# A change to a kernel

A Trainium2 kernel in raw Bass. Each change is traced through the code before it is run; then its result is given, and at the end why.

## The inputs

From the reference program:

~~~python
D_MODEL = 1024
BATCH = 1
SEQ = 512
DEPTH = 1
CHUNK = 64
SB_BLOCK = 128
SB_HEADS = 8
SB_HEAD_DIM = 64
SB_WIDTH = SB_HEADS * SB_HEAD_DIM
RET_HEADS = 8
RET_QK_DIM = 64
RET_V_DIM = 128
RET_QK_WIDTH = RET_HEADS * RET_QK_DIM
RET_V_WIDTH = RET_HEADS * RET_V_DIM
IN_COLS = 3 * SB_WIDTH + 2 * RET_QK_WIDTH + 2 * RET_V_WIDTH
N_BRANCHES = 2
ROPE_BASE = 10000.0
N_GROUPS = 4
EXPERTS_PER_GROUP = 4
N_EXPERTS = N_GROUPS * EXPERTS_PER_GROUP
TOP_K_IN_GROUP = 2
D_FF_EXPERT = 512
EPS = 1e-6
HEAD_DIM = 64
MIX_WIDTH = D_MODEL
N_HEADS_A = (MIX_WIDTH // 2) // HEAD_DIM
N_HEADS_B = (MIX_WIDTH // 2) // HEAD_DIM
D_NOPE = HEAD_DIM
D_ROPE = HEAD_DIM // 2
KV_RANK = 2 * HEAD_DIM
V_DIM = HEAD_DIM
IDX_HEADS = 8
IDX_DIM = HEAD_DIM
TOPK_MAX = 256
Q_BLOCK = 128
DILATED_PATTERNS = ((128, 1), (512, 4), (2048, 16))
CROSS_HEADS = 4
CROSS_HEAD_DIM = D_MODEL // CROSS_HEADS
MEM_TOKENS = 256
D_FF = 4 * D_MODEL
ROPE_THETA = 10000.0
NORM_EPS = 1e-6
_drawn_inputs = setup_inputs
def setup_inputs(seed=0):
    out = dict(first_inputs(seed))
    for name, value in second_inputs(seed + 1).items():
        if name != "x":
            out[name + "_2"] = value
    return out
def setup_inputs(seed=0):
    import zlib
    import numpy as np
    out = dict(_drawn_inputs(seed))
    spreads = {}
    factors = {'b_gate': 3.686,
     'ret_norm_g': 3.066,
     'b_group_router': 3.861,
     'b_expert_router': 4.508,
     'norm_mix_g_2': 3.004,
     'kv_norm_g_2': 8.0,
     'norm_cross_g_2': 8.0,
     'norm_mem_g_2': 8.0,
     'norm_mlp_g_2': 9.664,
     'norm_final_g_2': 7.425}
    for name, (base, spread) in spreads.items():
        noise = np.random.default_rng([zlib.crc32(name.encode()), seed]).standard_normal(out[name].shape)
        drawn = base * np.exp(spread * noise) if base else spread * noise
        out[name] = __import__('jax').numpy.asarray(drawn.astype(out[name].dtype))
    for name, factor in factors.items():
        out[name] = (out[name] * factor).astype(out[name].dtype)
    return out
~~~

## The kernel

This version passes the check below. Parts that the changes do not touch are left out, as marked.

~~~python
import numpy as np
import concourse.bass as bass
from concourse import mybir
F32 = mybir.dt.float32
FR = mybir.dt.float32r
I32 = mybir.dt.int32
U32 = mybir.dt.uint32
ACT = mybir.ActivationFunctionType
ALU = mybir.AluOpType
AX = mybir.AxisListType
P = 128
D = 1024
S = 512
KT = D // P
TB = S // P
HEADS = 8
HD = 64
RV = 128
NG, NE = 4, 16
NR = NG + NE
# ... lines 21 to 26 left out
EPS = 1e-6
BIG = 1e30
CHUNK_COLS = 2048
RING = 2
# ... lines 31 to 34 left out
SEG = {512: 0, 384: 512, 128: 896, 256: 1024}
SPAN = 1280
COLS = {}
# ... lines 38 to 40 left out
    COLS[_name] = _at
    _at += _n
N_COLS = _at
# ... lines 44 to 51 left out
FIRST_CHUNK, FIRST_TILE = {}, {}
_c = _t = 0
for _name, _n in LAYERS:
    FIRST_CHUNK[_name], FIRST_TILE[_name] = _c, _t
# ... lines 56 to 59 left out
def build(nc, d):
    BASE = 16512
    def at(name, kb, shape, dt=F32):
        return nc.alloc_sbuf_tensor_at(name, shape, dt, offset=BASE + int(kb * 1024))
    def sem(name):
        return nc.alloc_semaphore(name)
# ... lines 66 to 68 left out
    x_hi = at("x_hi", 48, [P, KT, S], FR)
    x_lo = at("x_lo", 64, [P, KT, S], FR)
    y_hi = at("y_hi", 80, [P, KT, S], FR)
    y_lo = at("y_lo", 96, [P, KT, S], FR)
    res = at("res", 112, [P, KT, S])
    ident = at("ident", 128, [P, P])
    neg_tri = at("neg_tri", 128.5, [P, P])
    neg_ones = at("neg_ones", 129, [P, P])
    ones = at("ones", 129.5, [P, P])
    before = at("before", 130, [P, P])
    cos64 = at("cos64", 130.5, [P, S])
    sin64 = at("sin64", 132.5, [P, S])
    cos32 = at("cos32", 134.5, [P, S])
    sin32 = at("sin32", 136.5, [P, S])
    cols = at("cols", 138.5, [P, N_COLS])
    def col(name, i=0):
        return cols[:, COLS[name] + i:COLS[name] + i + 1]
    psum = nc.alloc_psum_tensor("psum", [P, 8, 512], F32)
# ... lines 87 to 90 left out
    tile_done = sem("tile_done")
    bank_free = sem("bank_free")
    consts_landed = sem("consts_landed")
    def load_chunk(sp, c, i=0):
        if isinstance(c, int) and c >= N_CHUNKS:
            return
        if c >= RING:
            sp.wait_ge(lo_ready, c - 1 + RING * i)
        sp.dma_start(raw[c % RING][:, :], d["w_dense"][c + RING * i]).then_inc(raw_landed[c % RING], 16)
    def split_hi(act, c, tiles_before, i=0, ti=0):
        if c >= N_CHUNKS:
            return
        if c >= RING:
            act.wait_ge(tile_done, tiles_before + ti)
        act.wait_ge(raw_landed[c % RING], 16 * (c // RING + 1) + 16 * i)
        act.activation(w_hi[c % RING][:, :], raw[c % RING][:, :], ACT.Copy).then_inc(hi_ready, 1)
    def split_lo(pool, c, i=0):
        if c >= N_CHUNKS:
            return
        pool.wait_ge(hi_ready, c + 1 + RING * i)
        pool.tensor_tensor(w_lo[c % RING][:, :], raw[c % RING][:, :], w_hi[c % RING][:, :].bitcast(F32),
                           ALU.subtract).then_inc(lo_ready, 1)
# ... lines 113 to 123 left out
    def dense_sync(sp, name, after=None):
# ... lines 125 to 132 left out
    def dense_pool(pool, name, after=None):
# ... lines 134 to 141 left out
    def dense_act(act, name, evac=None, hooks=None, ahead=True):
        n, k = turns(name)
        c0, t0, per = FIRST_CHUNK[name], FIRST_TILE[name], per_chunk(name)
        if evac and t0:
            act.wait_ge(bank_free, t0 + 4)
        def body(i):
            for b in range(k):
                for m in range(per if evac else 0):
                    j = per * b + m
                    act.wait_ge(tile_done, t0 + 1 + j + k * per * i)
                    act.wait_ge(consts_landed, N_CONSTS)
                    evac(act, i, j, (t0 + j) % 4)
                if ahead or i < n - 1:
                    split_hi(act, c0 + 2 + b, t0 + per * (b + 1), i, k * per * i)
                if hooks and k * i + b in hooks:
                    hooks[k * i + b]()
        if hooks or not ahead:
            for i in range(n):
                body(i)
        else:
            loop(act, n, body)
# ... lines 163 to 178 left out
        def wait_split(self, pe, n):
            pe.wait_ge(self.done, self.first + n)
# ... lines 181 to 237 left out
        def wait_split(self, eng, n=KT):
            eng.wait_ge(n_low, self.s + n)
# ... lines 240 to 255 left out
        def warm_up(self, act):
            act.activation(warm[:, :], col("eps"), ACT.Sqrt)
# ... lines 258 to 265 left out
        def act_split(self, act):
            if self.hi is not None:
                for kt in range(KT):
                    act.wait_ge(n_scaled, KT * self.a + kt + 1)
                    act.activation(self.hi[:, kt, :], self.y[kt % 3][:, :], ACT.Copy).then_inc(n_high, 1)
# ... lines 271 to 287 left out
        def vector_split(self, dve, ready=None):
            if ready:
                ready()
            else:
                dve.wait_ge(n_inverted, self.u + 1)
            def low(kt):
                dve.wait_ge(n_high, self.s + kt + 1)
                dve.tensor_tensor(self.lo[:, kt, :], self.y[kt % 3][:, :], self.hi[:, kt, :].bitcast(F32),
                                  ALU.subtract).then_inc(n_low, 1)
            for kt in range(KT):
                if self.hi is not None and kt >= 3:
                    dve.wait_ge(n_low, self.s + kt - 2)
                y = self.y[kt % 3][:, :] if self.hi is not None else self.out[:, kt, :]
                dve.scalar_tensor_tensor(out=y, in0=self.x[:, kt, :], scalar=self.gain_of(kt), in1=self.rstd[:, :],
                                         op0=ALU.mult, op1=ALU.mult).then_inc(n_scaled, 1)
                if self.hi is not None and kt >= 1:
                    low(kt - 1)
            if self.hi is not None:
                low(KT - 1)
# ... lines 307 to 321 left out
    def link(dve, ins):
        steps["dve"] += 1
        ins.then_inc(dve_step, 1)
        dve.wait_ge(dve_step, steps["dve"])
# ... lines 326 to 406 left out
    Z = [flat[:, 1536 * b:1536 * b + SPAN] for b in range(2)]
# ... lines 408 to 458 left out
        def low(p):
            dve.wait_ge(y_high, p + 1)
            dve.tensor_tensor(y_lo[:, p, :], psum[:, 6 + p % 2, :], y_hi[:, p, :].bitcast(F32), ALU.subtract)\
               .then_inc(y_low, 1)
# ... lines 463 to 556 left out
        def move(self, sp, name, out, q, heads=4):
# ... lines 558 to 647 left out
    def retention_vector(dve):
        def decayed(h):
# ... lines 650 to 653 left out
            for j in range(TB):
                o, n = span(j)
                ins = dve.tensor_tensor(prod[h % 2][:, o:o + n], Z[h % 2][:, o:o + n], dec[h % 2][:, 0:n], ALU.mult)
# ... lines 657 to 694 left out
    norm2 = Norm("norm2", res, "ffn", 184, deferred=True)
# ... lines 696 to 710 left out
    def mix_scalar(act):
# ... lines 712 to 727 left out
        dense_act(act, "gate_ret", lambda e, i, j, bank: e.activation(
            gate2[:, bass.ds(4 * i + j, 1), :], psum[:, bank:bank + 1, :], ACT.Sigmoid,
            bias=cols[:, bass.ds(4 * i + j + COLS["bgate"] + KT, 1)]).then_inc(bank_free, 1))
# ... lines 731 to 782 left out
    expert_rows = nc.dram_tensor("expert_rows", [2 * S + P, D], F32).ap()
# ... lines 784 to 788 left out
    gates2 = at("expert_gates", 139.75, [P, 2, TB])
# ... lines 790 to 841 left out
    def wide(ap, shape, axis):
        return ap.unsqueeze(axis).to_broadcast(shape)
# ... lines 844 to 909 left out
    def route_scalar(act):
        def rows(q):
            for half in range(2):
# ... lines 913 to 915 left out
                act.activation(hn_tok[q % 2][:, half * 512:(half + 1) * 512], psum[:, 4 + half, :], ACT.Copy,
                               scale=tok_rstd[:, q:q + 1]).then_inc(tr_read, 1)
# ... lines 918 to 939 left out
    def route_vector(dve):
# ... lines 941 to 951 left out
        for q in range(TB):
            ins = dve.scalar_tensor_tensor(out=lg[:, q, :], in0=psum[:, 6, q * NR:(q + 1) * NR],
# ... lines 954 to 963 left out
        for q in range(TB):
            ins = dve.tensor_tensor(ml4[:, q], ml4[:, q], wide(gpen[:, q, :], [P, NG, 4], 2), ALU.add)
        link(dve, ins)
        first_best(ml[:, :, :], best[:, 0, :], eeq, eord, etop, eoh[:, 0], ranks[:, NG:NG + NE], NE)
        link(dve, dve.scalar_tensor_tensor(out=ml[:, :, :], in0=eoh[:, 0], scalar=-2 * BIG, in1=ml[:, :, :],
                                           op0=ALU.mult, op1=ALU.add))
# ... lines 970 to 975 left out
        for k in range(2):
            ins = dve.tensor_tensor(pick[:, k], psum[:, 6, 0:TB * NE].rearrange("p (q e) -> p q e", e=NE),
                                    eoh[:, k], ALU.mult)
        link(dve, ins)
        for k in range(2):
            ins = dve.tensor_reduce(rank[:, k, :], pick[:, k], AX.X, ALU.add)
# ... lines 982 to 987 left out
        link(dve, dve.scalar_tensor_tensor(out=slot[:, :, :], in0=w1[:, :, :], scalar=-float(P),
                                           in1=rank[:, :, :], op0=ALU.mult, op1=ALU.add))
# ... lines 990 to 994 left out
        for v in range(TB):
            ins = dve.tensor_tensor(list_hot[:, :, v, :], tagged[:, :, :, :].rearrange("p k q e -> p (k q) e"),
# ... lines 997 to 1032 left out
    with nc.Block() as block:
        @block.sync
        def _(sp):
            norm_qkv_sync(sp)
            gate_sync(sp)
            retention_sync(sp)
            mix_sync(sp)
            route_sync(sp)
        @block.gpsimd
        def _(pool):
            norm_qkv_gpsimd(pool)
            sticks_gpsimd(pool)
            gate_gpsimd(pool)
            mix_gpsimd(pool)
            route_gpsimd(pool)
        @block.scalar
        def _(act):
            norm_qkv_scalar(act)
            sticks_scalar(act)
            gate_scalar(act)
            retention_scalar(act)
            mix_scalar(act)
            route_scalar(act)
        @block.vector
        def _(dve):
            norm_qkv_vector(dve)
            sticks_vector(dve)
            gate_vector(dve)
            retention_vector(dve)
            mix_vector(dve)
            route_vector(dve)
        @block.tensor
        def _(pe):
            norm_qkv_tensor(pe)
            sticks_tensor(pe)
            gate_tensor(pe)
            retention_tensor(pe)
            mix_tensor(pe)
            route_tensor(pe)
# ... lines 1072 to 1096 left out
    with nc.Block() as block:
        @block.sync
        def _(sp):
            sp.wait_ge(kv_moved, 32)
            sp.wait_ge(credits, 1)
            def body(n, i, r):
                for s in range(MOE_AHEAD, MOE_RING):
                    sp.wait_ge(moe_used, MOE_RING * n + s + 1)
                    sp.dma_start(ring[s][:, :], d["w_moe"][bass.ds(i, 1), s - MOE_AHEAD].rearrange("a p n -> p (a n)"))\
                      .then_inc(moe_landed[s // 2], 16)
                for s in range(MOE_AHEAD):
                    sp.wait_ge(moe_used, MOE_RING * n + MOE_RING + s + 1)
                    sp.dma_start(ring[s][:, :], d["w_moe_ahead"][bass.ds(i, 1), s].rearrange("a p n -> p (a n)"))\
                      .then_inc(moe_landed[s // 2], 16)
            n_rounds = expert_loop(sp, body)
            for s in range(MOE_AHEAD // 2):
                sp.wait_ge(moe_landed[s], n_rounds * (32 * PAIRS) + 32)
                sp.sem_inc(wait_seen, 1)
        @block.gpsimd
        def _(pool):
            def body(n, i, r):
                for b in range(2):
                    pool.wait_ge(tr[1], 2 * n + b + 3)
                    pool.sem_inc(wait_seen, 1)
                    gather(pool, n + 2, b)
                    pool.tensor_copy(row_col[b][:, :], list_rows[:, bass.ds(2 * n + b, 1)]).then_inc(col_done, 1)
                    pool.wait_ge(col_done, 4 * n + 2 * b + 8)
                    pool.wait_ge(yy_read, 4 * n + 2 * b + 4)
                    pool.sem_inc(wait_seen, 1)
                    pool.indirect_dma_start(
                        out=expert_rows, in_=yo[b][:, :], in_offset=None,
                        out_offset=bass.IndirectOffsetOnAxis(ap=row_col[b][:, :].bitcast(U32), axis=0),
                        bounds_check=2 * S - 1, oob_is_err=False)\
                        .then_inc(y_stored[b], 16)
                for b in range(2):
                    pool.wait_ge(y_stored[b], 16 * n + 16)
                    pool.sem_inc(y_free, 1)
            for b in range(2):
                pool.wait_ge(tr[1], b + 1)
                pool.sem_inc(wait_seen, 1)
                gather(pool, 1, b)
            n_rounds = expert_loop(pool, body)
            for b in range(2):
                pool.wait_ge(xg_landed[b], n_rounds * (16 * PAIRS) + 32)
                pool.sem_inc(wait_seen, 1)
        @block.tensor
        def _(pe):
# ... lines 1144 to 1203 left out
        def _(act):
            def split_chunk(n, s):
                act.wait_ge(moe_landed[s // 2], 32 * n + 32)
                act.wait_ge(moe_used, MOE_RING * n + MOE_RING - MOE_HI + s + 1)
                act.activation(ring_hi[s % MOE_HI][:, :], ring[s][:, :], ACT.Copy).then_inc(moe_high, 1)
            def rows_high(n, b):
                for half in range(2):
                    act.wait_ge(tr[half], 2 * n + b + 1)
                    act.activation(xt_hi[b][:, 4 * half:4 * half + 4, :].rearrange("p k n -> p (k n)"),
                                   psum[:, 6 + half, :], ACT.Copy).then_inc(tr_high, 1)
# ... lines 1214 to 1257 left out
        def _(dve):
            def low_chunk(n, s):
                dve.wait_ge(moe_high, MOE_RING * n + s + 1)
                dve.tensor_tensor(ring_lo[s][:, :], ring[s][:, :], ring_hi[s % MOE_HI][:, :].bitcast(F32),
                                  ALU.subtract).then_inc(moe_low, 1)
            def rows_low(n, b):
                for half in range(2):
                    dve.wait_ge(tr_high, 4 * n + 2 * b + half + 1)
                    dve.tensor_tensor(xt_lo[b][:, 4 * half:4 * half + 4, :].rearrange("p k n -> p (k n)"),
                                      psum[:, 6 + half, :],
                                      xt_hi[b][:, 4 * half:4 * half + 4, :].rearrange("p k n -> p (k n)").bitcast(F32),
                                      ALU.subtract).then_inc(tr_ev[half], 1)
# ... lines 1270 to 1273 left out
            def hidden_low(n, b):
                dve.wait_ge(ht_high, 2 * n + b + 1)
                dve.tensor_tensor(hidt_lo[b][:, :, :].rearrange("p k n -> p (k n)"), psum[:, 2 * b, :],
                                  hidt_hi[b][:, :, :].rearrange("p k n -> p (k n)").bitcast(F32), ALU.subtract)\
# ... lines 1278 to 1303 left out
    yrow = [[at(f"yrow{k}{q}", 144 + 4 * (4 * k + q), [P, D]) for q in range(TB)] for k in range(2)]
    ysum = at("ysum", 176, [P, TB, D])
# ... lines 1306 to 1408 stand in the diff
    c_kv = at("c_kv", 90, [P, S])
    c_tok = at("c_tok", 94, [P, TB, P])
    bias = at("kept_bias", 178, [P, SPAN])
    q_b = at("q_b", 183, [P, 4, S])
    k_b = at("k_b", 191, [P, 4, S])
    v_b = at("v_b", 199, [P, TB, S])
    w_eff = at("w_eff", 207, [P, TB, HEADS])
    top8 = at("top8", 207.25, [P, 8])
# ... lines 1417 to 1423 stand in the diff
    wi = at("wi", 197, [P, S])
# ... lines 1425 to 1430 stand in the diff
            "in", "kv_norm_steps", "latents_t",
            "latents_t_read", "q_lat", "q_lat_read", "index", "index_relu", "index_added", "index_masked", "residual",
            "wi_read", "wi_turned", "wi_ready", "keys_rotated", "keys_moved"))
    INDEX = [(qt, h, SEG[P * (qt + 1)], P * (qt + 1)) for qt in range(1, TB) for h in range(HEADS)]
# ... lines 1435 to 1440 stand in the diff
        o = SEG[P]
        sp.dma_start(bias[:, o:o + P], d["causal"][:, o:o + P]).then_inc(proj_in, 16)
        load_chunk(sp, KEYS_C + 4)
        load_chunk(sp, KEYS_C + 5)
# ... lines 1445 to 1447 left out
        for name in names:
            to = {"q_idx": q_i, "q_b": q_b, "k_b": k_b}.get(name)
            if name == "q_rope":
                dense_sync(sp, name, after=lambda b: rot2.move_narrow(sp, name, q_a))
            else:
                if name == "q_b":
                    sp.wait_ge(ql_read, HEADS + 1)
# ... lines 1455 to 1465 stand in the diff
            for rows, odd in ((slice(96, 128), 0), (slice(32, 64), 1)):
                heads = t[rows, :, :].rearrange("p (k c) n -> p k c n", c=2)[:, :, odd]
                pool.memset(heads, 0.0).then_inc(fills, 1)
# ... lines 1469 to 1474 stand in the diff
            pool.affine_select(out=bias[:, o:o + P], in_=bias[:, o:o + P], compare_op=ALU.is_ge, fill=-BIG,
                               base=0, pattern=[[-1, P]], channel_multiplier=1).then_inc(li_masked, 1)
        for name in ("q_rope", "q_b", "k_b"):
# ... lines 1478 to 1487 stand in the diff
        split_hi(act, KEYS_C + 2, KEYS_T + 2)
        split_hi(act, KEYS_C + 3, KEYS_T + 3)
        dense_act(act, "q_idx")
# ... lines 1491 to 1502 stand in the diff
            if u >= 2:
                act.wait_ge(li_added, u - 1)
            act.activation(relu[u % 2][:, 0:n], psum[:, 4 + u % 4, 0:n], ACT.Relu).then_inc(li_relu, 1)
        act.wait_ge(ct_done, 1)
        act.activation(c_tok[:, :, :].rearrange("p q c -> p (q c)"), psum[:, 7, :], ACT.Copy).then_inc(ct_read, 1)
        for h in range(HEADS):
            r = HD * (h % 2)
            act.wait_ge(ql_done, h + 1)
            act.activation(k_a[r:r + HD, h, :], psum[r:r + HD, 4 + h % 4, :], ACT.Copy).then_inc(ql_read, 1)
        dense_act(act, "q_rope")
        act.wait_ge(k_moved, 32)
        for src, r, odd in ((k_both, HD, 0), (k_r, 0, 1)):
            for h in range(odd, HEADS, 2):
                ins = act.activation(k_a[r:r + 32, h, :], src[r:r + 32, :], ACT.Copy)
        ins.then_inc(ql_read, 1)
# ... lines 1518 to 1537 stand in the diff
                                     op0=ALU.mult, op1=ALU.mult).then_inc(x1_done, 1)
        dve.wait_ge(kv_steps, KV_ROOTED)
        dve.reciprocal(kv_rstd[:, :], kv_rms[:, :]).then_inc(kv_steps, 1)
# ... lines 1541 to 1546 stand in the diff
            if h == 0:
                dve.tensor_scalar(bias[:, o:o + n], relu[u % 2][:, 0:n], w_eff[:, qt, h:h + 1], None, ALU.mult)\
                   .then_inc(li_added, 1)
            else:
                dve.wait_ge(li_added, u)
                dve.scalar_tensor_tensor(out=bias[:, o:o + n], in0=relu[u % 2][:, 0:n],
                                         scalar=w_eff[:, qt, h:h + 1], in1=bias[:, o:o + n],
                                         op0=ALU.mult, op1=ALU.add).then_inc(li_added, 1)
        def keep_eight(qt):
            o, n = SEG[P * (qt + 1)], P * (qt + 1)
            link(dve, dve.max(top8[:, :], bias[:, o:o + n]))
            link(dve, dve.match_replace(bias[:, o:o + n], top8[:, :], bias[:, o:o + n], -3e38))
        rounds8 = [qt for qt in range(1, TB) for _ in range(TOPK // 8)]
        turns8 = [(12, lambda: rot2.vector(dve, "q_rope", 1, cos=cos32, sin=sin32)),
# ... lines 1561 to 1566 stand in the diff
                keep_eight(qt)
            done = upto
            turn()
        for qt in rounds8[done:]:
            keep_eight(qt)
        link(dve, dve.tensor_scalar(bias[:, 0:SEG[P]], bias[:, 0:SEG[P]], -2e38, -BIG, ALU.is_gt, ALU.mult))
# ... lines 1573 to 1579 stand in the diff
            wl = w_lo[slot][:, :].rearrange("p (m k n) -> p m k n", k=KT, n=P)
# ... lines 1581 to 1596 stand in the diff
        pe.wait_ge(k_moved, 32)
        pe.wait_ge(kv_steps, KV_ROOTED)
        pe.wait_ge(wi_ready, 1)
        pe.wait_ge(x1_done, KT)
        for u, (qt, h, o, n) in enumerate(INDEX):
# ... lines 1602 to 1609 left out
        for q in range(TB):
            mm = pe.transpose(psum[:, 7, q * P:(q + 1) * P], c_kv[:, q * P:(q + 1) * P], ident[:, :])
        mm.then_inc(ct_done, 1)
        pe.wait_ge(proj_in, 64)
        for h in range(HEADS):
# ... lines 1615 to 1619 left out
            pe.matmul(psum[r:r + HD, 4 + h % 4, :], w_uk[:, h, :], c_kv[:, :], start=True, stop=True)\
              .then_inc(ql_done, 1)
        for name in ("q_rope", "q_b", "k_b"):
            dense_pe(pe, name, x_hi, x_lo)
        dense_pe(pe, "v_b", x_hi, x_lo, token_major=True)
# ... lines 1625 to 1632 left out
    a_in, s_done, s_read, s_exp, s_inv, s_norm, s_norm_act, s_norm_pool, t_done, t_read, ol_done, ol_read, av_done, av_high, av_low = (
        sem("att_" + n) for n in ("in", "scores", "scores_read", "exp", "inverted", "normed", "normed_act",
                                  "normed_pool", "probs_t", "probs_t_read", "latents",
                                  "latents_read", "values", "values_high", "values_low"))
    def attend_sync(sp):
        sp.wait_ge(tile_done, FIRST_TILE["out2"])
        sp.dma_start(w_uv[:, :, :], d["w_uv"]).then_inc(a_in, 16)
        sp.dma_start(dil_bias[:, :], d["dil_bias"]).then_inc(a_in, 16)
    def attend_tensor(pe):
# ... lines 1642 to 1655 left out
        def transposes(h):
            for ready in (s_norm, s_norm_act, s_norm_pool):
                pe.wait_ge(ready, h + 1)
# ... lines 1659 to 1666 left out
        def values(h):
# ... lines 1668 to 1677 left out
            for j in range(TB):
# ... lines 1679 to 1682 left out
                mm = pe.matmul(out[:, S - n:S], lhs, prob_t[h % 2][:, o:o + n], start=(j == 0), stop=(j == TB - 1),
                               skip_group_check=True)
# ... lines 1685 to 1694 left out
        pe.wait_ge(bank_free, FIRST_TILE["out2"] + 4)
# ... lines 1696 to 1708 left out
    def attend_vector(dve):
        def low(p):
            dve.wait_ge(av_high, p + 1)
            dve.tensor_tensor(y_lo[:, p, :], psum[:, 7, :], y_hi[:, p, :].bitcast(F32), ALU.subtract)\
               .then_inc(av_low, 1)
        def softmax(h):
            b = h % 2
            scale = (HD + 32) ** -0.5 if h < HEADS else HD ** -0.5
# ... lines 1717 to 1723 left out
            for lo, hi, blocks in ((0, S, (3,)), (S, SPAN, (0, 1, 2))):
                link(dve, dve.tensor_tensor(score[b][:, lo:hi], Z[b][:, lo:hi], (bias if h < HEADS else dil_bias)[:, lo:hi],
                                            ALU.add))
                for qt in blocks:
                    n = P * (qt + 1)
                    ins = dve.tensor_reduce(smax[b][:, qt:qt + 1], score[b][:, SEG[n]:SEG[n] + n], AX.X, ALU.max)
# ... lines 1730 to 1732 left out
        def normalise(h):
            b = h % 2
            dve.wait_ge(s_exp, h + 1)
            dve.reciprocal(sinv[b][:, :], ssum[b][:, :]).then_inc(s_inv, 1)
            dve.wait_ge(s_inv, h + 1)
            for qt in range(2):
                n = P * (qt + 1)
                ins = dve.tensor_scalar(score[b][:, SEG[n]:SEG[n] + n], score[b][:, SEG[n]:SEG[n] + n],
                                        sinv[b][:, qt:qt + 1], None, ALU.mult)
            ins.then_inc(s_norm, 1)
# ... lines 1743 to 1752 left out
    def attend_scalar(act):
# ... lines 1754 to 1756 left out
        def exp(h):
            b = h % 2
            scale = (HD + 32) ** -0.5 if h < HEADS else HD ** -0.5
            act.wait_ge(s_read, 2 * h + 1)
            for qt in reversed(range(TB)):
# ... lines 1762 to 1764 left out
                ins = act.activation(score[b][:, SEG[n]:SEG[n] + n], score[b][:, SEG[n]:SEG[n] + n], ACT.Exp,
                                     bias=snmax[b][:, qt:qt + 1], scale=scale, accum_out=ssum[b][:, qt:qt + 1])
# ... lines 1767 to 1827 left out
    def cross_stage_scalar(act):
        residual_act(act, "out2", norm_cross, root=False, gained=lambda t: norm_cross.high_gained(act, t))
        dense_act(act, "q_cross", hooks={0: lambda: norm_cross.act_root(act)})
        def exp(h):
            act.wait_ge(cs_max, h + 1)
            for q in range(TB):
                ins = act.activation(cs[h % 2][:, q, :], flat[:, 1024 * (h % 2) + 256 * q:1024 * (h % 2) + 256 * (q + 1)],
# ... lines 1835 to 1843 left out
        def high(t):
            act.wait_ge(cv_done, t + 1)
            act.activation(y_hi[:, t, :], psum[:, 6 + t % 2, :], ACT.Copy).then_inc(cv_high, 1)
# ... lines 1847 to 1854 left out
    def cross_stage_vector(dve):
        def scaled(e, i, j, bank):
            e.wait_ge(tile_done, FIRST_TILE["q_cross"] + j + 1 + 4 * i)
            e.tensor_tensor(qc[:, bass.ds(4 * i + j, 1), :], psum[:, bank:bank + 1, :],
                            norm_cross.rstd[:, :].unsqueeze(1), ALU.mult).then_inc(bank_free, 1)
# ... lines 1860 to 1874 left out
        def low(t):
            dve.wait_ge(cv_high, t + 1)
            dve.tensor_tensor(y_lo[:, t, :], psum[:, 6 + t % 2, :], y_hi[:, t, :].bitcast(F32), ALU.subtract)\
               .then_inc(cv_low, 1)
# ... lines 1879 to 1889 left out
    def cross_stage_tensor(pe):
        dense_pe(pe, "out2", y_hi, y_lo, norm=Parts(av_low))
        dense_pe(pe, "q_cross", x_hi, x_lo, norm=norm_cross, hooks={0: lambda: norm_cross.pe(pe)})
        pe.wait_ge(bank_free, FIRST_TILE["o_cross"] + 4)
# ... lines 1894 to 1936 left out
    f_squared, f_high, f_low, stored = sem("mlp_squared"), sem("mlp_high"), sem("mlp_low"), sem("stored")
    ORDER = [n for n, _ in LAYERS[-2 * G:]]
    LAST = ORDER[-1]
    def mlp_sync(sp):
        for name in ORDER:
            dense_sync(sp, name)
        for k in range(4):
            norm_end2.wait_scaled(sp, 2 * (k + 1))
            sp.dma_start(d["out"][:, 2 * k:2 * k + 2, :], res[:, 2 * k:2 * k + 2, :]).then_inc(stored, 16)
# ... lines 1946 to 1951 left out
    def mlp_scalar(act):
        for name in ORDER:
            t0, c0, g = FIRST_TILE[name], FIRST_CHUNK[name], int(name[-1])
            if name[:2] == "up":
                for t in range(KT):
# ... lines 1957 to 1959 left out
                    act.activation(f_hi[g % 2][:, t, :], f_relu[t % 4][:, :], ACT.Square).then_inc(f_high, 1)
# ... lines 1961 to 1966 left out
    def mlp_vector(dve):
        def low(g, t):
            dve.wait_ge(f_high, KT * g + t + 1)
            dve.wait_ge(f_squared, KT * g + t + 1)
            dve.tensor_tensor(f_lo[g % 2][:, t, :], f_sq[t % 2][:, :], f_hi[g % 2][:, t, :].bitcast(F32),
                              ALU.subtract).then_inc(f_low, 1)
        norm_mlp.wait_inverted(dve)
        for name in ORDER:
            t0, g = FIRST_TILE[name], int(name[-1])
            if name[:2] == "up":
                dve.wait_ge(bank_free, t0 + 4)
                for t in range(KT):
                    dve.wait_ge(tile_done, t0 + t + 1)
# ... lines 1980 to 1982 left out
                    dve.scalar_tensor_tensor(out=f_relu[t % 4][:, :], in0=psum[:, (t0 + t) % 4, :], scalar=0.0,
                                             in1=norm_mlp.rstd[:, :], op0=ALU.max, op1=ALU.mult).then_inc(bank_free, 1)
# ... lines 1985 to 1989 left out
                    if t >= 1:
                        low(g, t - 1)
                low(g, KT - 1)
            else:
                add_residual(dve, name, norm_end2 if name == LAST else None)
        norm_end2.vector_split(dve)
    def mlp_tensor(pe):
        for name in ORDER:
            g = int(name[-1])
            if name[:2] == "up":
                dense_pe(pe, name, x_hi, x_lo, norm=norm_mlp if g == 0 else None,
                         hooks={0: lambda: norm_mlp.pe(pe)} if g == 0 else None)
            else:
                dense_pe(pe, name, f_hi[g % 2], f_lo[g % 2], norm=Parts(f_low, KT * g))
        norm_end2.pe(pe)
# ... lines 2005 to 2034 stand in the diff
            mlp_tensor(pe)
# ... lines 2036 to 2047 left out
def _layout(v):
# ... lines 2049 to 2059 left out
    parts = {
        "sb_q": w_in[:, o[0]:o[1]], "sb_k": w_in[:, o[1]:o[2]], "sb_v": w_in[:, o[2]:o[3]],
        "gate_sb": wg[:, :D], "sb_out": a["w_sb_out"][0],
# ... lines 2063 to 2096 left out
    cos_k = np.concatenate([np.cos(ang64[:HD]), np.cos(ang32[:32]), np.zeros((32, S))])
    sin_k = np.concatenate([-np.sin(ang64[:32]), np.sin(ang64[:32]), -np.sin(ang32[:16]), np.sin(ang32[:16]),
# ... lines 2099 to 2150 left out
~~~

## The check

Each version is built for the chip and then run in the instruction-level simulator with its race detector on. The run must end, and the outputs must be finite and agree with the reference within bounds. A version can fail by a data race, a semaphore race, a deadlock, NaN or inf, wrong values, a read of memory that it has not written, or a refusal by the build. The simulator fills memory that was never written with NaN and refuses most reads of bytes that still belong to an earlier tile.

## Change 1, to the kernel above

~~~diff
--- before.py
+++ after.py
@@ -1306,103 +1306,117 @@
     yrows_landed = [sem(f"yrows_landed{q}") for q in range(TB)]
     ys1, ys2, yt_done, yt_added = (sem("moe_sum_" + n) for n in ("first", "both", "transposed", "added"))
     hg = [at(f"h_gained{b}", 192 + 4 * b, [P, KT, P]) for b in range(2)]
-    esq = [at(f"end_sq{b}", 48 + 4 * b, [P, KT, P]) for b in range(2)]
-    r12_inv, esum = (at(f"end_{n}", 56 + 2 * i, [P, S]) for i, n in enumerate(("rms12", "mean")))
+    esq = [at(f"end_sq{b}", 80 + 4 * b, [P, KT, P]) for b in range(2)]
+    hy = [at(f"h_scaled{b}", 100 + 4 * b, [P, KT, P]) for b in range(2)]
+    r12_inv, esum = (at(f"end_{n}", 88 + 2 * i, [P, S]) for i, n in enumerate(("rms12", "mean")))
     erms = at("end_rms1", 204, [P, S])
     r1 = at("end_rstd1", 140, [P, S])
     r12 = at("end_rstd12", 142, [P, S])
     g12 = at("end_gain12", 206, [P, KT])
     hg_done, esq_done, esum_sq, esum_done, eroot = (
         sem("end_" + n) for n in ("gained", "squared", "squares_summed", "mean", "rooted"))
-    norm3 = Norm("norm3", res, g12, 154, hi=x_hi, lo=x_lo, y_kb=164, sums=False)
-    norm3.rstd = r12
-    with nc.Block() as block:
-        @block.sync
-        def _(sp):
-            for q in range(TB):
-                for k in range(2):
-                    sp.dma_start(yrow[k][q][:, :], expert_rows[k * S + q * P:k * S + (q + 1) * P, :])\
-                      .then_inc(yrows_landed[q], 16)
-                if q < RING:
-                    load_chunk(sp, FIRST_CHUNK["keys"] + q)
-            for b in range(RING):
-                load_chunk(sp, FIRST_CHUNK["keys"] + 2 + b)
-        @block.vector
-        def _(dve):
-            def add(n):
-                q, half = n // 2, n % 2
-                dve.wait_ge(yt_done, n + 1)
-                r4 = res[:, 4 * half:4 * half + 4, q * P:(q + 1) * P]
-                dve.tensor_tensor(r4, r4, psum[:, 1 + n % 4, :].rearrange("p (k n) -> p k n", n=P), ALU.add)\
-                   .then_inc(yt_added, 1)
-            g1, g2 = (cols[:, COLS[n]:COLS[n] + KT] for n in ("end1", "mix2"))
-            dve.tensor_tensor(g12[:, :], g1, g2, ALU.mult)
-            for q in range(TB):
-                dve.wait_ge(yrows_landed[q], 32)
-                dve.tensor_scalar(ysum[:, q, :], yrow[0][q][:, :], gates2[:, 0, q:q + 1], None, ALU.mult).then_inc(ys1, 1)
-                dve.wait_ge(ys1, q + 1)
-                dve.scalar_tensor_tensor(out=ysum[:, q, :], in0=yrow[1][q][:, :], scalar=gates2[:, 1, q:q + 1],
-                                         in1=ysum[:, q, :], op0=ALU.mult, op1=ALU.add).then_inc(ys2, 1)
-                if q >= 1:
-                    add(2 * q - 2)
-                    add(2 * q - 1)
-            add(6)
-            add(7)
-            dve.wait_ge(esum_sq, 2 * TB)
-            link(dve, dve.tensor_scalar(esum[:, :], psum[:, 5, :], EPS / D, EPS * EPS, ALU.mult, ALU.add))
-            dve.scalar_tensor_tensor(out=esum[:, :], in0=psum[:, 6, :], scalar=1.0 / D, in1=esum[:, :],
-                                     op0=ALU.mult, op1=ALU.add).then_inc(esum_done, 1)
-            dve.wait_ge(eroot, 1)
-            link(dve, dve.reciprocal(r12[:, :], r12_inv[:, :]))
-        @block.gpsimd
-        def _(pool):
-            for q in range(TB):
-                pool.wait_ge(yt_added, 2 * q + 2)
-                if q >= 2:
-                    pool.wait_ge(esq_done, 2 * (q - 1))
-                pool.tensor_tensor(hg[q % 2][:, :, :], res[:, :, q * P:(q + 1) * P],
-                                   wide(cols[:, COLS["end1"]:COLS["end1"] + KT], [P, KT, P], 2), ALU.mult)\
-                    .then_inc(hg_done, 1)
-                if q < RING:
-                    split_lo(pool, FIRST_CHUNK["keys"] + q)
-        @block.scalar
-        def _(act):
-            for q in range(TB):
-                act.wait_ge(yt_added, 2 * q + 2)
-                if q >= 1:
-                    act.wait_ge(esum_sq, 2 * q - 1)
-                act.activation(esq[0][:, :, :], res[:, :, q * P:(q + 1) * P], ACT.Square).then_inc(esq_done, 1)
-                act.wait_ge(hg_done, q + 1)
-                if q >= 1:
-                    act.wait_ge(esum_sq, 2 * q)
-                act.activation(esq[1][:, :, :], hg[q % 2][:, :, :], ACT.Square).then_inc(esq_done, 1)
-                if q < RING:
-                    split_hi(act, FIRST_CHUNK["keys"] + q, FIRST_TILE["keys"])
-            norm3.warm_up(act)
-            act.wait_ge(esum_done, 1)
-            act.activation(r12_inv[:, :], esum[:, :], ACT.Sqrt).then_inc(eroot, 1)
-            act.activation(erms[:, :], psum[:, 5, :], ACT.Sqrt, scale=1.0 / D, bias=col("eps")).then_inc(eroot, 1)
-        @block.tensor
-        def _(pe):
-            def sums(q):
-                for m in range(2):
-                    pe.wait_ge(esq_done, 2 * q + m + 1)
-                    for kt in range(KT):
-                        mm = pe.matmul(psum[:, 5 + m, q * P:(q + 1) * P], ones[:, :], esq[m][:, kt, :],
-                                       start=(kt == 0 and q == 0), stop=(kt == KT - 1), skip_group_check=True)
-                    mm.then_inc(esum_sq, 1)
-            for n in range(2 * TB):
-                q, half = n // 2, n % 2
-                pe.wait_ge(ys2, q + 1)
-                if n >= 4:
-                    pe.wait_ge(yt_added, n - 3)
-                for k in range(4):
-                    mm = pe.transpose(psum[:, 1 + n % 4, k * P:(k + 1) * P],
-                                      ysum[:, q, (4 * half + k) * P:(4 * half + k + 1) * P], ident[:, :])
-                mm.then_inc(yt_done, 1)
-                if half and q >= 1:
-                    sums(q - 1)
-            sums(TB - 1)
+    y_scaled, y_split, xq_low, r12_done, tables_done = (
+        sem("end_" + n) for n in ("scaled", "split_high", "split_low", "inverted", "tables_scaled"))
+    tok_r12 = at("end_rstd12_tokens", 207.5625, [P, TB])
+    def combine_sync(sp):
+        for q in range(TB):
+            for k in range(2):
+                sp.dma_start(yrow[k][q][:, :], expert_rows[k * S + q * P:k * S + (q + 1) * P, :])\
+                  .then_inc(yrows_landed[q], 16)
+            if q < RING:
+                load_chunk(sp, FIRST_CHUNK["keys"] + q)
+        for b in range(RING):
+            load_chunk(sp, FIRST_CHUNK["keys"] + 2 + b)
+    def combine_vector(dve):
+        def add(n):
+            q, half = n // 2, n % 2
+            dve.wait_ge(yt_done, n + 1)
+            r4 = res[:, 4 * half:4 * half + 4, q * P:(q + 1) * P]
+            dve.tensor_tensor(r4, r4, psum[:, 1 + n % 4, :].rearrange("p (k n) -> p k n", n=P), ALU.add)\
+               .then_inc(yt_added, 1)
+        def scaled(q):
+            dve.wait_ge(yt_added, 2 * q + 2)
+            if q >= 2:
+                dve.wait_ge(xq_low, q - 1)
+            dve.tensor_tensor(hy[q % 2][:, :, :], res[:, :, q * P:(q + 1) * P], wide(g12[:, :], [P, KT, P], 2), ALU.mult)\
+               .then_inc(y_scaled, 1)
+        def low(q):
+            dve.wait_ge(y_split, q + 1)
+            dve.tensor_tensor(x_lo[:, :, q * P:(q + 1) * P], hy[q % 2][:, :, :],
+                              x_hi[:, :, q * P:(q + 1) * P].bitcast(F32), ALU.subtract).then_inc(xq_low, 1)
+        g1, g2 = (cols[:, COLS[n]:COLS[n] + KT] for n in ("end1", "mix2"))
+        link(dve, dve.tensor_tensor(g12[:, :], g1, g2, ALU.mult))
+        for q in range(TB):
+            dve.wait_ge(yrows_landed[q], 32)
+            dve.tensor_scalar(ysum[:, q, :], yrow[0][q][:, :], gates2[:, 0, q:q + 1], None, ALU.mult).then_inc(ys1, 1)
+            dve.wait_ge(ys1, q + 1)
+            dve.scalar_tensor_tensor(out=ysum[:, q, :], in0=yrow[1][q][:, :], scalar=gates2[:, 1, q:q + 1],
+                                     in1=ysum[:, q, :], op0=ALU.mult, op1=ALU.add).then_inc(ys2, 1)
+            if q >= 1:
+                add(2 * q - 2)
+                add(2 * q - 1)
+                scaled(q - 1)
+            if q >= 2:
+                low(q - 2)
+        add(6)
+        add(7)
+        scaled(3)
+        low(2)
+        low(3)
+        dve.wait_ge(esum_sq, 2 * TB)
+        link(dve, dve.tensor_scalar(esum[:, :], psum[:, 5, :], EPS / D, EPS * EPS, ALU.mult, ALU.add))
+        dve.scalar_tensor_tensor(out=esum[:, :], in0=psum[:, 6, :], scalar=1.0 / D, in1=esum[:, :],
+                                 op0=ALU.mult, op1=ALU.add).then_inc(esum_done, 1)
+        dve.wait_ge(eroot, 1)
+        dve.reciprocal(r12[:, :], r12_inv[:, :]).then_inc(r12_done, 1)
+    def combine_gpsimd(pool):
+        for q in range(TB):
+            pool.wait_ge(yt_added, 2 * q + 2)
+            if q >= 2:
+                pool.wait_ge(esq_done, 2 * (q - 1))
+            pool.tensor_tensor(hg[q % 2][:, :, :], res[:, :, q * P:(q + 1) * P],
+                               wide(cols[:, COLS["end1"]:COLS["end1"] + KT], [P, KT, P], 2), ALU.mult)\
+                .then_inc(hg_done, 1)
+            if q < RING:
+                split_lo(pool, FIRST_CHUNK["keys"] + q)
+    def combine_scalar(act):
+        for q in range(TB):
+            act.wait_ge(yt_added, 2 * q + 2)
+            if q >= 1:
+                act.wait_ge(esum_sq, 2 * q - 1)
+            act.activation(esq[0][:, :, :], res[:, :, q * P:(q + 1) * P], ACT.Square).then_inc(esq_done, 1)
+            act.wait_ge(y_scaled, q + 1)
+            act.activation(x_hi[:, :, q * P:(q + 1) * P], hy[q % 2][:, :, :], ACT.Copy).then_inc(y_split, 1)
+            act.wait_ge(hg_done, q + 1)
+            if q >= 1:
+                act.wait_ge(esum_sq, 2 * q)
+            act.activation(esq[1][:, :, :], hg[q % 2][:, :, :], ACT.Square).then_inc(esq_done, 1)
+            if q < RING:
+                split_hi(act, FIRST_CHUNK["keys"] + q, FIRST_TILE["keys"])
+        norm2.warm_up(act)
+        act.wait_ge(esum_done, 1)
+        act.activation(r12_inv[:, :], esum[:, :], ACT.Sqrt).then_inc(eroot, 1)
+        act.activation(erms[:, :], psum[:, 5, :], ACT.Sqrt, scale=1.0 / D, bias=col("eps")).then_inc(eroot, 1)
+    def combine_tensor(pe):
+        def sums(q):
+            for m in range(2):
+                pe.wait_ge(esq_done, 2 * q + m + 1)
+                for kt in range(KT):
+                    mm = pe.matmul(psum[:, 5 + m, q * P:(q + 1) * P], ones[:, :], esq[m][:, kt, :],
+                                   start=(kt == 0 and q == 0), stop=(kt == KT - 1), skip_group_check=True)
+                mm.then_inc(esum_sq, 1)
+        for n in range(2 * TB):
+            q, half = n // 2, n % 2
+            pe.wait_ge(ys2, q + 1)
+            if n >= 4:
+                pe.wait_ge(yt_added, n - 3)
+            for k in range(4):
+                mm = pe.transpose(psum[:, 1 + n % 4, k * P:(k + 1) * P],
+                                  ysum[:, q, (4 * half + k) * P:(4 * half + k + 1) * P], ident[:, :])
+            mm.then_inc(yt_done, 1)
+            if half and q >= 1:
+                sums(q - 1)
+        sums(TB - 1)
     q_a = at("q_sparse", 144, [P, HEADS, S])
     k_a = at("k_sparse", 160, [P, HEADS, S])
     k_r = at("k_rope", 176, [P, S])
@@ -1417,7 +1431,7 @@
     q_i = at("q_idx", 80, [P, 4, S])
     k_i = at("k_idx", 88, [P, S])
     w_uk = at("w_uk", 92, [P, HEADS, HD])
-    relu = [at(f"relu{b}", 140 + 2 * b, [P, S]) for b in range(2)]
+    relu = [at(f"relu{b}", kb, [P, S]) for b, kb in enumerate((183, 197))]
     KV_SUMMED, KV_ROOTED, KV_INVERTED, KV_NORMED = 1, 2, 3, 4
     kv_sq, kv_rms, kv_rstd = (at(f"kv_{n}", 183 + 2 * i, [P, S]) for i, n in enumerate(("sq", "rms", "rstd")))
     k_both = at("k_both", 189, [P, S])
@@ -1425,6 +1439,7 @@
     cos_k, sin_k = at("cos_k", 199, [P, S]), at("sin_k", 201, [P, S])
     rot2 = Rotary("rot2", (96, 104), [("q_idx", 2, 8), ("q_rope", 1, 16), ("q_b", 2, 8), ("k_b", 2, 8)])
     kc_t = [at(f"keys_t{b}", 170 + 2 * b, [P, S]) for b in range(2)]
+    kv_squared, r12_turned = sem("proj_kv_squared"), sem("proj_rstd12_tokens")
     proj_in, kv_steps, ct_done, ct_read, ql_done, \
         ql_read, li_done, li_relu, li_added, li_masked, x1_done, wi_read, wi_turned, wi_ready, k_rotated, k_moved = (
             sem("proj_" + n) for n in (
@@ -1435,6 +1450,9 @@
     names = ("q_idx", "q_nope", "q_rope", "q_b", "k_b", "v_b")
     KEYS_C, KEYS_T = FIRST_CHUNK["keys"], FIRST_TILE["keys"]
     def project_sync(sp):
+        sp.wait_ge(yt_added, 2 * TB)
+        sp.wait_ge(esq_done, 2 * TB)
+        sp.wait_ge(xq_low, TB)
         sp.dma_start(cos_k[:, :], d["cos_k"]).then_inc(proj_in, 16)
         sp.dma_start(sin_k[:, :], d["sin_k"]).then_inc(proj_in, 16)
         sp.dma_start(w_uk[:, :, :], d["w_uk"]).then_inc(proj_in, 16)
@@ -1455,11 +1473,14 @@
                 dense_sync(sp, name, after=to and (lambda b: rot2.move(sp, name, to, b)))
     def project_gpsimd(pool):
         split_lo(pool, KEYS_C + 2)
+        pool.wait_ge(r12_done, 1)
+        for table in (cos64, sin64):
+            pool.tensor_tensor(table[:, :], table[:, :], r12[:, :], ALU.mult).then_inc(tables_done, 1)
         pool.wait_ge(bank_free, KEYS_T + 3 + 4)
         pool.tensor_tensor(k_both[:, :], kc_t[0][:, :], kc_t[1][:, :], ALU.add).then_inc(k_rotated, 1)
         split_lo(pool, KEYS_C + 3)
         dense_pool(pool, "q_idx", after=lambda e, i, b: rot2.pool(e, "q_idx", b))
-        norm3.wait_split(pool)
+        pool.wait_ge(xq_low, TB)
         pool.wait_ge(lo_ready, FIRST_CHUNK["q_idx"] + 4)
         n = 2
         for t in (q_a, k_a):
@@ -1469,6 +1490,8 @@
                 n += 1
                 pool.wait_ge(fills, n)
         dense_pool(pool, "q_nope")
+        for table in (cos32, sin32):
+            pool.tensor_tensor(table[:, :], table[:, :], r12[:, :], ALU.mult).then_inc(tables_done, 1)
         for qt in range(1, TB):
             o = SEG[P * (qt + 1)] + P * qt
             pool.wait_ge(li_added, HEADS * qt)
@@ -1478,10 +1501,8 @@
             dense_pool(pool, name, after=lambda e, i, b: rot2.pool(e, name, b))
         dense_pool(pool, "v_b")
     def project_scalar(act):
-        norm3.act_split(act)
-        act.wait_ge(tile_done, KEYS_T + 1)
-        act.activation(c_kv[:, :], psum[:, KEYS_T % 4, :], ACT.Copy)
-        act.activation(kv_sq[:, :], psum[:, KEYS_T % 4, :], ACT.Square).then_inc(bank_free, 1)
+        act.wait_ge(bank_free, KEYS_T + 5)
+        act.activation(kv_sq[:, :], c_kv[:, :], ACT.Square).then_inc(kv_squared, 1)
         act.wait_ge(tile_done, KEYS_T + 2)
         act.activation(wi[96:96 + HEADS, :], psum[96:96 + HEADS, (KEYS_T + 1) % 4, :], ACT.Copy,
                        scale=HEADS ** -0.5 * HD ** -0.5).then_inc(wi_read, 1)
@@ -1491,12 +1512,13 @@
         act.wait_ge(kv_steps, KV_SUMMED)
         act.activation(kv_rms[:, :], psum[:, 4, :], ACT.Sqrt, scale=1.0 / P, bias=col("eps")).then_inc(kv_steps, 1)
         act.wait_ge(wi_turned, 1)
-        act.activation(w_eff[:, :, :].rearrange("p q h -> p (q h)"), psum[:, 5, 0:TB * HEADS], ACT.Copy)\
-           .then_inc(wi_ready, 1)
-        def q_nope(e, i, j, bank):
-            e.activation(q_a[0:HD, 2 * j, :], psum[0:HD, bank, :], ACT.Copy)
-            e.activation(q_a[HD:P, 2 * j + 1, :], psum[HD:P, bank, :], ACT.Copy).then_inc(bank_free, 1)
-        dense_act(act, "q_nope", q_nope)
+        act.activation(tok_r12[:, :], psum[:, 5, 64:64 + TB], ACT.Copy).then_inc(r12_turned, 1)
+        act.wait_ge(r12_turned, 1)
+        for q in range(TB):
+            ins = act.activation(w_eff[:, q, :], psum[:, 5, q * HEADS:(q + 1) * HEADS], ACT.Copy,
+                                 scale=tok_r12[:, q:q + 1])
+        ins.then_inc(wi_ready, 1)
+        dense_act(act, "q_nope")
         for u in range(len(INDEX)):
             n = INDEX[u][3]
             act.wait_ge(li_done, u + 1)
@@ -1518,20 +1540,28 @@
         for name in ("q_b", "k_b"):
             dense_act(act, name)
         dense_act(act, "v_b", lambda e, i, j, bank: e.activation(
-            v_b[:, j % 4, 256 * (j // 4):256 * (j // 4) + 256], psum[:, bank, 0:256], ACT.Copy).then_inc(bank_free, 1))
+            v_b[:, j % 4, 256 * (j // 4):256 * (j // 4) + 256], psum[:, bank, 0:256], ACT.Copy,
+            scale=tok_r12[:, j % 4:j % 4 + 1]).then_inc(bank_free, 1))
     def project_vector(dve):
-        norm3.vector_split(dve, ready=lambda: None)
         dve.wait_ge(proj_in, 64)
-        dve.wait_ge(bank_free, KEYS_T + 1 + 4)
+        dve.wait_ge(r12_done, 1)
+        for table in (cos_k, sin_k):
+            ins = dve.tensor_tensor(table[:, :], table[:, :], r12[:, :], ALU.mult)
+        link(dve, ins)
+        dve.wait_ge(bank_free, KEYS_T + 4)
+        dve.wait_ge(tile_done, KEYS_T + 1)
+        dve.tensor_tensor(c_kv[:, :], psum[:, KEYS_T % 4, :], r12[:, :], ALU.mult).then_inc(bank_free, 1)
         dve.wait_ge(tile_done, KEYS_T + 2)
         dve.wait_ge(wi_read, 1)
         dve.tensor_tensor(kc_t[0][:, :], psum[:, (KEYS_T + 1) % 4, :], cos_k[:, :], ALU.mult).then_inc(bank_free, 1)
         dve.wait_ge(tile_done, KEYS_T + 3)
         dve.tensor_tensor(kc_t[1][:, :], psum[:, (KEYS_T + 2) % 4, :], sin_k[:, :], ALU.mult).then_inc(bank_free, 1)
+        dve.wait_ge(eroot, 2)
         link(dve, dve.reciprocal(r1[:, :], erms[:, :]))
         for kt in range(KT // 2):
             dve.scalar_tensor_tensor(out=res[:, kt, :], in0=res[:, kt, :], scalar=col("end1", kt), in1=r1[:, :],
                                      op0=ALU.mult, op1=ALU.mult).then_inc(x1_done, 1)
+        dve.wait_ge(tables_done, 2)
         rot2.vector(dve, "q_idx", 2)
         for kt in range(KT // 2, KT):
             dve.scalar_tensor_tensor(out=res[:, kt, :], in0=res[:, kt, :], scalar=col("end1", kt), in1=r1[:, :],
@@ -1541,6 +1571,12 @@
         dve.wait_ge(kv_steps, KV_INVERTED)
         dve.scalar_tensor_tensor(out=c_kv[:, :], in0=c_kv[:, :], scalar=col("kv"), in1=kv_rstd[:, :],
                                  op0=ALU.mult, op1=ALU.mult).then_inc(kv_steps, 1)
+        dve.wait_ge(bank_free, FIRST_TILE["q_nope"] + 4)
+        for j in range(4):
+            t = FIRST_TILE["q_nope"] + j
+            dve.wait_ge(tile_done, t + 1)
+            dve.tensor_tensor(q_a[0:HD, 2 * j, :], psum[0:HD, t % 4, :], r12[0:HD, :], ALU.mult)
+            dve.tensor_tensor(q_a[HD:P, 2 * j + 1, :], psum[HD:P, t % 4, :], r12[HD:P, :], ALU.mult).then_inc(bank_free, 1)
         dve.wait_ge(wi_ready, 1)
         for u, (qt, h, o, n) in enumerate(INDEX):
             dve.wait_ge(li_relu, u + 1)
@@ -1561,6 +1597,7 @@
                   (22, lambda: rot2.vector(dve, "q_b", 1)), (29, lambda: rot2.vector(dve, "q_b", 1, 1)),
                   (36, lambda: rot2.vector(dve, "k_b", 1)), (42, lambda: rot2.vector(dve, "k_b", 1, 1))]
         dve.wait_ge(li_masked, TB - 1)
+        dve.wait_ge(tables_done, 4)
         done = 0
         for upto, turn in turns8:
             for qt in rounds8[done:upto]:
@@ -1573,7 +1610,7 @@
         o = SEG[2 * P]
         link(dve, dve.tensor_scalar(bias[:, o:o + 2 * P], bias[:, o:o + 2 * P], -2e38, -BIG, ALU.is_gt, ALU.mult))
     def project_tensor(pe):
-        norm3.wait_split(pe, 1)
+        pe.wait_ge(xq_low, TB)
         for m in range(3):
             slot = (KEYS_C + m // 2) % RING
             wh = w_hi[slot][:, :].rearrange("p (m k n) -> p m k n", k=KT, n=P)
@@ -1581,16 +1618,18 @@
             pe.wait_ge(lo_ready, KEYS_C + m // 2 + 1)
             pe.wait_ge(bank_free, KEYS_T + m + 1)
             for kt in range(KT):
-                if m == 0:
-                    norm3.wait_split(pe, kt + 1)
                 mm = three_pass(pe, psum[:, (KEYS_T + m) % 4, :], wh[:, m % 2, kt, :], wl[:, m % 2, kt, :],
                                 x_hi[:, kt, :], x_lo[:, kt, :], kt == 0, kt == KT - 1)
             mm.then_inc(tile_done, 1)
         dense_pe(pe, "q_idx", x_hi, x_lo)
+        pe.wait_ge(kv_squared, 1)
         pe.matmul(psum[:, 4, :], ones[:, :], kv_sq[:, :], start=True, stop=True).then_inc(kv_steps, 1)
         for q in range(TB):
             mm = pe.transpose(psum[:, 5, q * HEADS:(q + 1) * HEADS], wi[96:96 + HEADS, q * P:(q + 1) * P],
                               ident[96:96 + HEADS, 96:96 + HEADS])
+        for q in range(TB):
+            mm = pe.matmul(psum[:, 5, 64 + q:65 + q], r12[:, q * P:(q + 1) * P], ident[:, 0:1], start=True, stop=True,
+                           skip_group_check=True)
         mm.then_inc(wi_turned, 1)
         dense_pe(pe, "q_nope", x_hi, x_lo)
         rot2.wait(pe, "q_idx", 1)
@@ -2005,30 +2044,35 @@
     with nc.Block() as block:
         @block.sync
         def _(sp):
+            combine_sync(sp)
             project_sync(sp)
             attend_sync(sp)
             cross_stage_sync(sp)
             mlp_sync(sp)
         @block.gpsimd
         def _(pool):
+            combine_gpsimd(pool)
             project_gpsimd(pool)
             attend_gpsimd(pool)
             cross_stage_gpsimd(pool)
             mlp_gpsimd(pool)
         @block.scalar
         def _(act):
+            combine_scalar(act)
             project_scalar(act)
             attend_scalar(act)
             cross_stage_scalar(act)
             mlp_scalar(act)
         @block.vector
         def _(dve):
+            combine_vector(dve)
             project_vector(dve)
             attend_vector(dve)
             cross_stage_vector(dve)
             mlp_vector(dve)
         @block.tensor
         def _(pe):
+            combine_tensor(pe)
             project_tensor(pe)
             attend_tensor(pe)
             cross_stage_tensor(pe)
~~~

### Trace

1. The diff in order.
 - Buffers: `esq` moves from 48/52 to 80/84 KiB, `r12_inv` and `esum` to 88/90. `hy` is new at 100/104, and `tok_r12` is new at 207.5625.
 - `norm3` goes. The combine block becomes `combine_*` functions inside the large block.
 - `combine_vector` gains `scaled` and `low`; `combine_scalar` gains the `x_hi` copy. x_hi/x_lo now hold res·g12 without r12.
 - New semaphores: `y_scaled`, `y_split`, `xq_low`, `r12_done`, `tables_done`, `kv_squared`, `r12_turned`.
 - `relu` moves from 140/142 to 183/197.
 - `project_sync` gains three waits.
 - Pool scales cos64/sin64 and later cos32/sin32. DVE scales cos_k/sin_k, evacuates c_kv and q_nope, and waits `eroot` 2.
 - ACT makes `kv_sq` from c_kv and scales `w_eff` and `v_b` by `tok_r12`.
 - PE waits `xq_low`, then adds four one-column matmuls into bank 5.

2. Is the mathematics preserved? The old operand was res·g12·r12, with r12 depending on token only. Keys tile 0 becomes c_kv through `psum[:, KEYS_T % 4, :], r12[:, :]`. Tiles 1 and 2 go through cos_k and sin_k, both multiplied by r12. The index weights sit on rows 96:104 of tile 1 and are multiplied through `scale=tok_r12[:, q:q + 1]` after turning to token-major. q_idx, q_b and k_b rotate with the scaled cos64/sin64, q_rope with cos32/sin32, q_nope with r12, and v_b with `tok_r12[:, j % 4:...]`, where j%4 is the token block of the destination. Every consumer of x_hi/x_lo gets exactly one factor, and the kv norm is taken of the scaled c_kv.

3. What does `tok_r12` hold? The matmul is `r12[:, q*P:(q+1)*P]` transposed times `ident[:, 0:1]`, so out[m] = r12[0, qP+m]. r12 is equal on all partitions because the sums come through `ones`. `start=True` in bank 5 clears bits but not data, as the Trainium skill's PSUM page says, so the turned wi in columns 0:32 stays and nothing there accumulates. `wi_turned` rides on the last matmul, and matmuls complete in order, so the transposes are covered.

4. Can the combine loop stall? By hand:
 - DVE q=0 gives ys2=1. At q=1: ys2=2, add(0), add(1), scaled(0).
 - ACT trip 0: yt_added 2, esq0, then y_scaled 1, x_hi copy (y_split 1), hg_done 1, esq1.
 - PE after n=3 runs sums(0) on esq_done 1 and 2; both come.
 - DVE q=2: add(2), add(3), scaled(1), low(0) on y_split 1.
 - ACT trip 1 needs esum_sq 1, given by sums(0). DVE q=3: scaled(2) needs xq_low 1, present; low(1) needs y_split 2, which depends on y_scaled 2 only.
 - Last: add(6), add(7), scaled(3) on xq_low 2, low(2), low(3). ACT trip 3 needs esum_sq 5 and 6 from sums(2), which PE reaches after n=7; n=7 needs yt_added 4 and ys2 4, both earlier.
 All trips advance.

5. Is `hy` reused early? scaled(2) overwrites hy[0] after xq_low 1. low(0) waited on y_split 1, so the ACT read is finished too. scaled reads res after its own wait on yt_added 2q+2, and g12 is behind `link`.

6. With the block boundary gone, who protects overlapped bytes?
 - cos_k at 199–201 lies on hg[1] (196–200). `sp.wait_ge(esq_done, 2 * TB)` puts the DMA after the last read.
 - bias at 178–183 lies on ysum (176–192). yt_added 8 implies all transposes are done.
 - c_kv at 90 lies on esum. Its ACT Sqrt read precedes eroot 1, on which DVE waits before r12.
 - k_i at 88 lies on r12_inv, whose only reader is the reciprocal before r12_done.
 - q_i at 80–88 lies on esq. The q_idx tiles follow sums(3) on PE, and the move follows those tiles.
 - The rot2 staging from 96/104 may touch hy (100–108). DVE writes it after low(3), whose y_split waits cover the ACT reads.
 - wi at 197 lies on hg[1]; ACT itself read that earlier, and its esum_sq waits cover it.
 - q_a and k_a fills touch yrow. Pool waits xq_low 4, behind the yrow reads on DVE.
 None is left open.

7. res is overwritten by the x1 products. Readers on the other engines are Pool hg and ACT esq. DVE passed esum_sq 8, which follows esq_done 8 and hg_done 4. erms is now guarded by `dve.wait_ge(eroot, 2)`.

8. relu0 at 183–185 falls on kv_sq. ACT has waited KV_SUMMED, so PE has read it. relu1 at 197–199 falls on wi; ACT waited wi_turned. q_b (183–191) and k_b (191–199) are rotated in `turns8`, after the INDEX loop on DVE, so their moves follow the last relu read. r1 at 140 and r12 at 142 now survive for q_nope and for Pool's cos32 scaling.

9. PSUM. Combine used banks 1–4 for transposes and 5, 6 for sums. PE starts keys after xq_low 4, which follows add(7), so banks 1–3 have been read. Bank 5 is read by ACT for erms. PE writes it again only after kv_squared 1, a later ACT instruction on a strict FIFO queue. Bank 4 follows the same wait. DVE reads keys tile 1 only after wi_read, so ACT and DVE do not meet in that bank.

10. bank_free counting. Tile t released means t+5. DVE waits KEYS_T+4, evacuates c_kv, and the count is KEYS_T+5, which ACT awaits. The next increment needs wi_read, issued by ACT after that wait, so only one increment can satisfy it. Pool's KEYS_T+7 follows all three. q_nope waits FIRST_TILE+4 and adds four on DVE; its first-half write is an earlier instruction on the same engine. ACT's `dense_act(act, "q_nope")` no longer increments, so the total stays right.

11. Could the project order deadlock? Pool's first split_lo needs hi_ready KEYS_C+3, which ACT gives after kv_sq and wi; those need c_kv, r12 and proj_in 64 (four DMAs of 16, issued before the later chunk loads). Pool then scales cos64 and sin64, while DVE waits tables_done 2 after kc_t[1]; tile 2 needs lo_ready KEYS_C+2, made in the combine part. DVE reaches q_nope after KV_ROOTED and KV_INVERTED, and the KV_SUMMED matmul that both follow is ahead of PE's q_nope. No cycle appears.

12. Remaining points. r12 is ready for PE through kv_squared, c_kv and r12_done. Operands are legal: Pool touches SBUF only, and DVE has one PSUM input each time with matching start partitions 0 or 64. tok_r12 ends at 207.5625 KiB + 16 bytes: 16512 + 212544 + 16 = 229072, under 229376. Whether an unseen small attend buffer shares those bytes, and how many semaphores exist in all, the printed lines do not show. Norm's left-out constructor and any left-out use of norm3 are likewise unseen.

13. Weighing: no race, cycle or missing factor was found. The riskiest new access is the cos_k DMA over hg[1] without the block boundary, closed by `sp.wait_ge(esq_done, 2 * TB)`. The forecast is a pass, with a residual risk of an unseen overlap or an ordering the detector judges more strictly.

Verdict before the run: it passes the check (chance of passing: 80 in 100).

### Result

The version passed the check. It also gave the right result on a Trainium2 chip.

## Why change 1 passed

A near version failed with a data race:

~~~text
RaceCondition: Single-core race (core 0)
WRITE(relu1_5381) without proper synchronization with prior op READ(end_rstd12_5363) which is DVE instruction #477, but this WRITE is only synchronized with DVE instructions through #468.
Prior Instruction I-7113 : DVE TensorTensor wait:S[tile_done]>=115 out=[dt.float32@q_sparse_5366_set+3072:[[4096, 64], [1, 512]]] in=[dt.float32@psum_set+1024:[[4096, 64], [1, 512]], dt.float32@end_rstd12_5363_set:[[512, 64], [1, 512]]] op=AluOpType.mult 
[cut]
~~~

From that version to this one:

~~~diff
--- before.py
+++ after.py
@@ -1432,5 +1432,5 @@
     k_i = at("k_idx", 88, [P, S])
     w_uk = at("w_uk", 92, [P, HEADS, HD])
-    relu = [at(f"relu{b}", 140 + 2 * b, [P, S]) for b in range(2)]
+    relu = [at(f"relu{b}", kb, [P, S]) for b, kb in enumerate((183, 197))]
     KV_SUMMED, KV_ROOTED, KV_INVERTED, KV_NORMED = 1, 2, 3, 4
     kv_sq, kv_rms, kv_rstd = (at(f"kv_{n}", 183 + 2 * i, [P, S]) for i, n in enumerate(("sq", "rms", "rstd")))
~~~

`r12` (`end_rstd12`) sits at 142 KiB, 2 KiB long. The change gives it late readers. DVE now evacuates q_nope with `psum[0:HD, t % 4, :], r12[0:HD, :]`, and Pool scales cos32 and sin32 by `r12[:, :]` after `dense_pool(pool, "q_nope")`.

ACT no longer evacuates q_nope: `dense_act(act, "q_nope")` only splits chunks. ACT then enters the INDEX loop, whose only wait before u = 2 is `act.wait_ge(li_done, u + 1)`. The index products in banks 4 to 7 do not depend on `q_a`, so nothing printed makes the first two relu writes, u = 0 and u = 1, follow these DVE reads.

The old `140 + 2 * b` put `relu1` at 142, exactly on `r12`. The message names that pair: the write of `relu1` against DVE #477, whose output at +3072 is row 6 of `q_a`, the first half of j = 3; the order held only through #468. `enumerate((183, 197))` removes the overlap.

The new places are free. 183 holds `kv_sq`, read by PE before KV_SUMMED. 197 holds `wi`, read by the transposes before `wi_turned`. ACT waits on both.

In the old kernel `r12` served only `norm3`'s scaling, which the split x_hi/x_lo that PE consumes already follow. The deciding rule, that a write to shared bytes needs proper synchronization with each earlier reader, is in the message.

The trace in hindsight. The forecast was right. Step 8 decided it: both relu buffers were checked on their new bytes, and `r12` at 142 was seen to survive.

False: step 4, "depends on y_scaled 2 only": ACT reaches that copy only after `act.wait_ge(esum_sq, 2 * q - 1)`, here `esum_sq` 1, which sums(0) gives, so the loop still advances. Step 6, "its esum_sq waits cover it". ACT's last such wait is `esum_sq` 6, which covers trips 0 to 2; trip 3's read of `hg[1]` is covered by `act.wait_ge(esum_done, 1)`, which follows `esum_sq` 8. Step 8, "r1 at 140 and r12 at 142 now survive for q_nope": q_nope reads only `r12`. Step 11, "needs only dense_pool q_nope": Pool also passes `pool.wait_ge(fills, n)` first.

Step 13 ranked another access as riskiest. The overlap and semaphore doubts of step 12 rested on left-out lines; the pass settles them.

To carry over. When a change gives an old buffer later readers on another engine, list every tensor placed on its bytes and find, for each, the wait that puts its first write after the new last read.
